# A change to a kernel

A Trainium2 kernel in Tile. Each change is traced through the code before it is run; then its result is given, and at the end why.

## The inputs

From the reference program:

~~~python
D_MODEL = 1024
BATCH = 1
SEQ = 512
DEPTH = 1
FOX_HEADS = 8
FOX_HEAD_DIM = 64
FOX_WIDTH = FOX_HEADS * FOX_HEAD_DIM
FOX_Q_BLOCK = 128
MOBA_HEADS = 8
MOBA_HEAD_DIM = 64
MOBA_WIDTH = MOBA_HEADS * MOBA_HEAD_DIM
MOBA_BLOCK = 256
MOBA_TOPK = 3
MOBA_Q_CHUNK = 16
MLSTM_HEADS = 4
MLSTM_QK_DIM = 64
MLSTM_V_DIM = 128
MLSTM_QK_WIDTH = MLSTM_HEADS * MLSTM_QK_DIM
MLSTM_V_WIDTH = MLSTM_HEADS * MLSTM_V_DIM
MLSTM_CHUNK = 64
MLSTM_CONV = 4
N_BRANCHES = 3
BRANCH_WIDTH = 512
RMS_EPS = 1e-6
NEG = -1e30
SPLIT_SIZES = (
    FOX_WIDTH, FOX_WIDTH, FOX_WIDTH, FOX_WIDTH, FOX_HEADS,
    MOBA_WIDTH, MOBA_WIDTH, MOBA_WIDTH, MOBA_WIDTH,
    2 * MLSTM_QK_WIDTH, MLSTM_V_WIDTH, MLSTM_V_WIDTH, MLSTM_V_WIDTH,
    MLSTM_HEADS, MLSTM_HEADS,
    N_BRANCHES * D_MODEL,
)
IN_WIDTH = int(sum(SPLIT_SIZES))
SPLIT_POINTS = tuple(int(v) for v in np.cumsum(SPLIT_SIZES)[:-1])
kernel_name = "hybrid_fox_moba_mlstm_gated_parallel"
_drawn_inputs = setup_inputs
def setup_inputs(seed: int = 0) -> dict:
    key = jax.random.key(seed)
    ks = jax.random.split(key, 12)
    f32 = jnp.float32
    x = jax.random.normal(ks[0], (BATCH, SEQ, D_MODEL), f32)
    norm_g = 1.0 + 0.02 * jax.random.normal(ks[1], (DEPTH, D_MODEL), f32)
    w_in = jax.random.normal(ks[2], (DEPTH, D_MODEL, IN_WIDTH), f32) * D_MODEL ** -0.5
    fox_b_f = (jnp.linspace(1.0, 4.0, FOX_HEADS, dtype=f32)[None, :]
               + 0.05 * jax.random.normal(ks[3], (DEPTH, FOX_HEADS), f32))
    mlstm_conv_w = jax.random.normal(ks[4], (DEPTH, MLSTM_CONV, 2 * MLSTM_QK_WIDTH), f32) * MLSTM_CONV ** -0.5
    mlstm_b_i = 0.1 * jax.random.normal(ks[5], (DEPTH, MLSTM_HEADS), f32)
    mlstm_b_f = (jnp.linspace(3.0, 6.0, MLSTM_HEADS, dtype=f32)[None, :]
                 + 0.05 * jax.random.normal(ks[6], (DEPTH, MLSTM_HEADS), f32))
    mlstm_head_g = 1.0 + 0.02 * jax.random.normal(ks[7], (DEPTH, MLSTM_V_WIDTH), f32)
    w_branch = jax.random.normal(ks[8], (DEPTH, N_BRANCHES, BRANCH_WIDTH, D_MODEL), f32) * BRANCH_WIDTH ** -0.5
    w_out = jax.random.normal(ks[9], (DEPTH, D_MODEL, D_MODEL), f32) * (0.5 * D_MODEL ** -0.5)
    final_norm_g = 1.0 + 0.02 * jax.random.normal(ks[10], (D_MODEL,), f32)
    return {"x": x, "norm_g": norm_g, "w_in": w_in, "fox_b_f": fox_b_f,
            "mlstm_conv_w": mlstm_conv_w, "mlstm_b_i": mlstm_b_i, "mlstm_b_f": mlstm_b_f,
            "mlstm_head_g": mlstm_head_g, "w_branch": w_branch, "w_out": w_out,
            "final_norm_g": final_norm_g}
def setup_inputs(seed=0):
    import zlib
    import numpy as np
    out = dict(_drawn_inputs(seed))
    spreads = {}
    factors = {'norm_g': 7.118, 'mlstm_b_i': 8.0, 'mlstm_head_g': 8.0, 'final_norm_g': 2.92}
    for name, (base, spread) in spreads.items():
        noise = np.random.default_rng([zlib.crc32(name.encode()), seed]).standard_normal(out[name].shape)
        drawn = base * np.exp(spread * noise) if base else spread * noise
        out[name] = __import__('jax').numpy.asarray(drawn.astype(out[name].dtype))
    for name, factor in factors.items():
        out[name] = (out[name] * factor).astype(out[name].dtype)
    return out
~~~

## The kernel

This version passes the check below.

~~~python
from contextlib import ExitStack
import concourse.bass as bass
import concourse.tile as tile
from concourse import mybir
from concourse.masks import make_identity
from concourse._compat import with_exitstack
F32 = mybir.dt.float32
F32R = mybir.dt.float32r
AF = mybir.ActivationFunctionType
ALU = mybir.AluOpType
PSUM = bass.MemoryType.PSUM
DRAM = bass.MemoryType.DRAM
P = 128
S = 512
D = 1024
NB = S // P
KD = D // P
HD = 64
BW = 512
KB = BW // P
UC = 256
EPS = 1e-6
NEG = -1e30
BIG = 3e38
W_RAW = 2
W_SPLIT = 3
AHEAD = 3
FETCH = 5
UNIT = 6 * KD * S
A_Q, A_K, A_V, A_Z, A_F = 0, 512, 1024, 1536, 2048
B_Q, B_K, B_V, B_Z = 2056, 2568, 3080, 3592
C_QK, C_V, C_O, C_Z, C_I, C_F = 4104, 4616, 5128, 5640, 6152, 6156
GATES = 6160
R_CF, R_CI, R_AF = 0, 32, 64
LO = 8
NR = R_AF + 8
@with_exitstack
def hybrid_kernel(ctx: ExitStack, tc: tile.TileContext, x, norm_g, w_in, fox_b_f, mlstm_conv_w,
                  mlstm_b_i, mlstm_b_f, mlstm_head_g, w_branch, w_out, final_norm_g, out):
    nc = tc.nc
    x, out = x[0], out[0]
    w_in_v = w_in[0].rearrange("(k p) c -> p k c", p=P)
    w_out_v = w_out[0].rearrange("(k p) c -> p k c", p=P)
    w_br_v = [w_branch[0, n].rearrange("(k p) c -> p k c", p=P) for n in range(3)]
    const = ctx.enter_context(tc.tile_pool(name="const", bufs=1))
    hn_pool = ctx.enter_context(tc.tile_pool(name="hn", bufs=1))
    wpool = ctx.enter_context(tc.tile_pool(name="w", bufs=1))
    ypool = ctx.enter_context(tc.tile_pool(name="y", bufs=1))
    ev = ctx.enter_context(tc.tile_pool(name="ev", bufs=4))
    small = ctx.enter_context(tc.tile_pool(name="small", bufs=8))
    dram = ctx.enter_context(tc.tile_pool(name="scratch", bufs=1, space=DRAM))
    ps_pj = ctx.enter_context(tc.tile_pool(name="ps_pj", bufs=3, space=PSUM))
    ps_s = ctx.enter_context(tc.tile_pool(name="ps_s", bufs=2, space=PSUM))
    ps_t = ctx.enter_context(tc.tile_pool(name="ps_t", bufs=2, space=PSUM))
    ps_o = ctx.enter_context(tc.tile_pool(name="ps_o", bufs=1, space=PSUM))
    def split(hi, lo, src, scale=1.0):
        nc.scalar.activation(hi, src, AF.Copy, scale=scale)
        if scale == 1.0:
            nc.vector.tensor_tensor(lo, src, hi.bitcast(F32), ALU.subtract)
        else:
            nc.vector.scalar_tensor_tensor(lo, src, scale, hi.bitcast(F32), op0=ALU.mult, op1=ALU.subtract)
    class Unit:
        def __init__(self, view, c0, nk=KD, pool=None):
            self.view, self.c0, self.nk, self.pool = view, c0, nk, pool
            self.halves = [None] * (nk // 4)
            self.raws = [None] * (nk // 4)
        def fetch(self, h):
            raw = wpool.tile([P, 4, UC], F32, name="w_raw", bufs=W_RAW)
            nc.sync.dma_start(raw, self.view[:, 4 * h:4 * h + 4, self.c0:self.c0 + UC])
            self.raws[h] = raw
        def load(self, h, eng=None):
            if self.halves[h] is not None:
                return
            if self.raws[h] is None:
                self.fetch(h)
            pool, bufs = (self.pool or split_pool)[0]
            raw = self.raws[h]
            hi = pool.tile([P, 4, UC], F32R, name="w_hi", bufs=bufs)
            lo = pool.tile([P, 4, UC], F32R, name="w_lo", bufs=bufs)
            nc.scalar.activation(hi, raw, AF.Copy)
            (eng or nc.vector).tensor_tensor(lo, raw, hi.bitcast(F32), ALU.subtract)
            self.halves[h] = hi, lo
    class Quarter(Unit):
        def __init__(self, c, q, pool=None):
            super().__init__(w_out_v, c * BW, 4, pool)
            self.q = q
        def fetch(self, h):
            raw = wpool.tile([P, 4, UC], F32, name="w_raw", bufs=W_RAW)
            nc.sync.dma_start(raw.rearrange("p (k a) c -> p k (a c)", k=2),
                              self.view[:, 2 * self.q:2 * self.q + 2, self.c0:self.c0 + BW])
            self.raws[h] = raw
        def wide(self):
            return [t.rearrange("p (k a) c -> p k (a c)", k=2) for t in self.halves[0]]
    split_pool = [(wpool, W_SPLIT)]
    fin_pool = []
    queue = []
    look = [1, 1]
    def ahead(u, h):
        i = queue.index((u, h))
        for w, hw in queue[i:i + look[0]]:
            w.load(hw)
        for w, hw in queue[i + look[0]:i + look[1]]:
            if w.raws[hw] is None:
                w.fetch(hw)
    def proj_cols(u, act_hi, act_lo, evac):
        banks = [ps_pj.tile([P, S], F32, name="pj") for _ in range(2)]
        for h in range(u.nk // 4):
            ahead(u, h)
            hi, lo = u.halves[h]
            for b in range(2):
                cs = slice(b * P, b * P + P)
                bank = banks[b]
                for kk in range(4):
                    k = 4 * h + kk
                    nc.tensor.matmul(bank, hi[:, kk, cs], act_hi(k), start=k == 0, stop=False)
                    nc.tensor.matmul(bank, hi[:, kk, cs], act_lo(k), start=False, stop=False)
                    nc.tensor.matmul(bank, lo[:, kk, cs], act_hi(k), start=False, stop=k == u.nk - 1)
                    if k == u.nk - 1:
                        evac(b, bank)
                    yield 3 * S
    def proj_rows(u, act_hi, act_lo, evac, per=2):
        for tp in range(NB // per):
            bank = ps_pj.tile([P, per, UC], F32, name="pj")
            for t in range(per):
                tb = per * tp + t
                reg = bank[:, t]
                ts_ = slice(tb * P, tb * P + P)
                for h in range(2):
                    ahead(u, h)
                    hi, lo = u.halves[h]
                    for kk in range(4):
                        k = 4 * h + kk
                        nc.tensor.matmul(reg, act_hi(k)[:, ts_], hi[:, kk], start=k == 0, stop=False)
                        nc.tensor.matmul(reg, act_hi(k)[:, ts_], lo[:, kk], start=False, stop=False)
                        nc.tensor.matmul(reg, act_lo(k)[:, ts_], hi[:, kk], start=False, stop=k == KD - 1)
                        if k == KD - 1 and t == per - 1:
                            evac(tp, bank)
                        yield 3 * UC
    def run(*mains):
        for m in mains:
            for _ in m:
                pass
    def weave(mains, total, side, part=1.0):
        done, at = 0, 0
        for m in mains:
            for cost in m:
                at += cost
                while done < len(side) and at * len(side) >= part * total * (done + 1):
                    side[done]()
                    done += 1
        for f in side[done:]:
            f()
    ident = const.tile([P, P], F32, name="ident")
    make_identity(nc, ident)
    mask_q = const.tile([P, P], F32, name="mask_q")
    nc.gpsimd.memset(mask_q, 0.0)
    nc.gpsimd.affine_select(out=mask_q, in_=mask_q, pattern=[[-1, P]], compare_op=ALU.is_ge,
                            fill=NEG, base=0, channel_multiplier=1)
    mask_s = const.tile([P, P], F32, name="mask_s")
    nc.gpsimd.memset(mask_s, 0.0)
    nc.gpsimd.affine_select(out=mask_s, in_=mask_s, pattern=[[1, P]], compare_op=ALU.is_ge,
                            fill=NEG, base=0, channel_multiplier=-1)
    alibi = const.tile([P, S], F32, name="alibi")
    nc.gpsimd.iota(alibi, pattern=[[1, S]], base=P - S, channel_multiplier=-1,
                   allow_small_or_imprecise_dtypes=True)
    nc.gpsimd.affine_select(out=alibi, in_=alibi, pattern=[[-1, S]], compare_op=ALU.is_ge,
                            fill=NEG, base=S - P, channel_multiplier=1)
    eps_t = const.tile([P, 1], F32, name="eps_t")
    nc.gpsimd.memset(eps_t, EPS)
    mhalf = const.tile([P, 1], F32, name="mhalf")
    nc.gpsimd.memset(mhalf, -0.5)
    ones_r = const.tile([P, P], F32R, name="ones_r")
    nc.vector.tensor_scalar(ones_r, ident, 0.0, 1.0, op0=ALU.mult, op1=ALU.add)
    h_hi = hn_pool.tile([P, KD, S], F32R, name="h_hi")
    h_lo = hn_pool.tile([P, KD, S], F32R, name="h_lo")
    hh = lambda k: h_hi[:, k]
    hl = lambda k: h_lo[:, k]
    a_col = const.tile([P, NB, 4], F32, name="a_col")
    NGV = KB + 4 * KB
    gv = const.tile([P, NGV], F32, name="gv")
    gv4 = const.tile([P, KB], F32, name="gv4")
    scr = dram.tile([16, S], F32, name="scr")
    scr_r = dram.tile([4, S], F32, name="scr_r")
    merged = hn_pool.tile([P, KD, S], F32, name="merged")
    phase = ExitStack()
    att = phase.enter_context(tc.tile_pool(name="att", bufs=1))
    def new_bias():
        return att.tile([P, S], F32, name="bias", bufs=4)
    b_f = const.tile([NR, 1], F32, name="b_f")
    nc.vector.memset(b_f, 0.0)
    w_f = const.tile([P, KD, 16], F32, name="w_f")
    ctx.enter_context(tc.manual_schedule(engines={mybir.EngineType.PE}))
    def gate_rows():
        w_fs = att.tile([P, KD, P], F32R, name="pth", bufs=2)
        nc.vector.tensor_scalar(w_fs, h_hi[:, :, S - P:S].bitcast(F32), 0.0, None, op0=ALU.mult)
        for c, r, n in ((0, R_CF, 4), (4, R_CI, 4), (8, R_AF, 8)):
            split(w_fs[:, :, r:r + n], w_fs[:, :, r + LO:r + LO + n], w_f[:, :, c:c + n])
        fps = ps_pj.tile([P, S], F32, name="pj")
        for k in range(KD):
            nc.tensor.matmul(fps, w_fs[:, k], hh(k), start=k == 0, stop=False)
            nc.tensor.matmul(fps, w_fs[:, k], hl(k), start=False, stop=k == KD - 1)
        pre, shifted, lg, ones_s = (new_bias() for _ in range(4))
        cum = ev.tile([P, S], F32, name="ev")
        nc.scalar.activation(pre, fps, AF.Copy)
        nc.sync.dma_start(shifted[0:NR], pre[LO:LO + NR])
        nc.vector.scalar_tensor_tensor(pre[0:NR], pre[0:NR], b_f, shifted[0:NR], op0=ALU.add, op1=ALU.add)
        nc.scalar.activation(lg[0:NR], pre[0:NR], AF.Abs)
        nc.scalar.activation(lg[0:NR], lg[0:NR], AF.Exp, scale=-1.0)
        nc.scalar.activation(lg[0:NR], lg[0:NR], AF.Ln, bias=1.0)
        nc.vector.scalar_tensor_tensor(lg[0:NR], pre[0:NR], 0.0, lg[0:NR], op0=ALU.min, op1=ALU.subtract)
        nc.gpsimd.memset(ones_s, 1.0)
        nc.vector.tensor_tensor_scan(cum[0:NR], ones_s[0:NR], lg[0:NR], 0.0, op0=ALU.mult, op1=ALU.add)
        af = slice(R_AF, R_AF + 8)
        nc.scalar.activation(lg[af], cum[af], AF.Copy, scale=-1.0)
        nc.sync.dma_start(scr[0:8], lg[af])
        a_row, nm, em = shifted[0:4], ones_s[0:4], lg[0:4]
        nc.scalar.activation(a_row, pre[R_CI:R_CI + 4], AF.Copy)
        nc.vector.tensor_tensor(a_row, a_row, cum[0:4], ALU.subtract)
        nc.vector.tensor_tensor_scan(nm, a_row, a_row, 0.0, op0=ALU.max, op1=ALU.max)
        nc.vector.tensor_scalar(nm, nm, -1.0, None, op0=ALU.mult)
        nc.sync.dma_start(scr[8:12], nm)
        nc.vector.tensor_tensor(em, nm, cum[0:4], ALU.subtract)
        nc.scalar.activation(em, em, AF.Exp)
        nc.sync.dma_start(scr[12:16], em)
        def columns():
            aps = ps_o.tile([P, S], F32, name="po")
            for b in range(NB):
                nc.tensor.transpose(aps[:, 4 * b:4 * b + 4], a_row[:, b * P:(b + 1) * P], ident[0:4, 0:4])
            nc.vector.tensor_copy(a_col, aps[:, 0:4 * NB].rearrange("p (b h) -> p b h", h=4))
        return columns
    def rows(e):
        return slice(HD * e, HD * e + HD), slice(HD - HD * e, P - HD * e)
    def make_q(src, scale, name):
        res = []
        for e in range(2):
            r, o = rows(e)
            t = stk.tile([P, S], F32R, name=name)
            nc.scalar.activation(t[r], src[r], AF.Copy, scale=scale)
            nc.vector.scalar_tensor_tensor(t[o], src[r], scale, t[r].bitcast(F32),
                                           op0=ALU.mult, op1=ALU.subtract)
            res.append(t)
        return res
    def make_k(src, scale, name):
        res = []
        for e in range(2):
            r, o = rows(e)
            th = stk.tile([P, S], F32R, name=name + "h")
            tl = stk.tile([P, S], F32R, name=name + "l")
            nc.scalar.activation(th[r], src[r], AF.Copy, scale=scale)
            nc.vector.scalar_tensor_tensor(tl[r], src[r], scale, th[r].bitcast(F32),
                                           op0=ALU.mult, op1=ALU.subtract)
            nc.sync.dma_start(th[o].bitcast(F32), th[r].bitcast(F32))
            nc.sync.dma_start(tl[o].bitcast(F32), tl[r].bitcast(F32))
            res.append((th, tl))
        return res
    def silu2(bank, tag="zs"):
        z = att.tile([P, S], F32, name=tag, bufs=4)
        t = ev.tile([P, S], F32, name="ev")
        nc.scalar.activation(t, bank, AF.Tanh, scale=0.5)
        nc.vector.scalar_tensor_tensor(z, t, 1.0, bank, op0=ALU.add, op1=ALU.mult)
        return z
    def new_y():
        return (ypool.tile([P, S], F32R, name="y_hi", bufs=6),
                ypool.tile([P, S], F32R, name="y_lo", bufs=6))
    class Group:
        def __init__(self, g, cq, ck, cv, cz, bias, ys):
            self.g, self.bias, self.ys = g, bias, ys
            self.q, self.k, self.z = [], [], []
            self.u = {n: Unit(w_in_v, c + g * UC) for n, c in (("q", cq), ("k", ck), ("v", cv), ("z", cz))}
        def units(self, order):
            return [self.u[n] for n in order]
        def mains(self, order):
            return [getattr(self, "proj_" + n)() for n in order]
        def proj_q(self):
            def evac(b, bank):
                self.q += make_q(bank, HD ** -0.5, "sq_")
            yield from proj_cols(self.u["q"], hh, hl, evac)
        def proj_k(self):
            def evac(b, bank):
                self.k += make_k(bank, 1.0, "sk_")
            yield from proj_cols(self.u["k"], hh, hl, evac)
        def proj_z(self):
            yield from proj_cols(self.u["z"], hh, hl, lambda b, bank: self.z.append(silu2(bank)))
        def proj_v(self):
            self.v = att.tile([P, NB, 2, 2 * P], F32R, name="v", bufs=2)
            def evac(tp, bank):
                src = bank.rearrange("p t (r a b) -> p (t r) a b", r=2, b=HD)
                v = self.v[:, 2 * tp:2 * tp + 2].rearrange("p t r c -> p (t r) c")
                hi = v.rearrange("p r (a b) -> p r a b", b=HD)[:, :, 0:4:3, :]
                lo = v[:, :, HD:3 * HD].rearrange("p r (a b) -> p r a b", b=HD)
                nc.scalar.activation(hi, src, AF.Copy)
                nc.vector.tensor_tensor(lo, src, hi.bitcast(F32), ALU.subtract)
            yield from proj_rows(self.u["v"], hh, hl, evac)
        def scores(self, n):
            h, half = divmod(n, 2)
            if half == 0:
                self.bt = self.bias(4 * self.g + h)
            whole, diag = self.bt
            kh, kl = self.k[h]
            self.pr[n] = []
            for i in (2 * half, 2 * half + 1):
                w = (i + 1) * P
                sp = ps_s.tile([P, S], F32, name="sp")
                qs = self.q[h][:, i * P:(i + 1) * P]
                nc.tensor.matmul(sp[:, :w], qs, kh[:, :w], start=True, stop=False)
                nc.tensor.matmul(sp[:, :w], qs, kl[:, :w], start=False, stop=True)
                pr = (att.tile([P, S], F32, name="pr", bufs=2) if half else
                      att.tile([P, 2 * P], F32, name="pr0", bufs=2))
                nmax = small.tile([P, 1], F32, name="nmax")
                if diag is None:
                    nc.vector.tensor_tensor_reduce(pr[:, :w], sp[:, :w], whole[:, S - w:S], -1.0, BIG,
                                                   ALU.add, ALU.min, nmax)
                else:
                    dmax = small.tile([P, 1], F32, name="dmax") if i else nmax
                    ds_ = slice(w - P, w)
                    nc.vector.tensor_tensor_reduce(pr[:, ds_], sp[:, ds_], diag[:, ds_], -1.0, BIG,
                                                   ALU.add, ALU.min, dmax)
                    if i:
                        nc.vector.tensor_tensor_reduce(pr[:, :w - P], sp[:, :w - P], whole[:, :w - P], -1.0,
                                                       dmax, ALU.add, ALU.min, nmax)
                den = small.tile([P, 1], F32, name="den")
                nc.scalar.activation(pr[:, :w], pr[:, :w], AF.Exp, bias=nmax, scale=-1.0, accum_out=den)
                rden = small.tile([P, 1], F32, name="rden")
                nc.vector.reciprocal(rden, den)
                nc.scalar.activation(pr[:, :w], pr[:, :w], AF.Copy, scale=rden)
                self.pr[n].append(pr)
        def transposes(self, n):
            half = n % 2
            pth = att.tile([P, NB, 2 * P], F32R, name="pth", bufs=2)
            ptl = att.tile([P, NB, 2 * P], F32R, name="ptl", bufs=2)
            for ii, pr in enumerate(self.pr.pop(n)):
                i = 2 * half + ii
                tp = ps_t.tile([P, S], F32, name="pt")
                for j in range(i + 1):
                    nc.tensor.transpose(tp[:, j * P:(j + 1) * P], pr[:, j * P:(j + 1) * P], ident)
                cs = slice(ii * P, ii * P + P)
                split(pth[:, 0:i + 1, cs], ptl[:, 0:i + 1, cs],
                      tp[:, :(i + 1) * P].rearrange("p (j q) -> p j q", q=P))
            self.pt[n] = pth, ptl
        def values(self, n):
            h, half = divmod(n, 2)
            p, e = divmod(h, 2)
            pth, ptl = self.pt.pop(n)
            if half == 0:
                self.po = ps_o.tile([P, S], F32, name="po")
            po = self.po
            last = 2 * half + 1
            for j in range(last + 1):
                o0 = P if j == last else 0
                reg = po[:, half * 2 * P + o0:(half + 1) * 2 * P]
                vj = self.v[:, j, p, e * P:e * P + P]
                nc.tensor.matmul(reg, vj, pth[:, j, o0:], start=j == 0, stop=False)
                nc.tensor.matmul(reg, vj, ptl[:, j, o0:], start=False, stop=j == last)
            if half == 1:
                r, o = rows(e)
                if e == 0:
                    self.comb = ev.tile([P, S], F32, name="ev")
                comb = self.comb
                nc.scalar.activation(comb[r], po[o], AF.Copy)
                nc.vector.tensor_tensor(comb[r], po[r], comb[r], ALU.add)
                if e == 1:
                    nc.vector.scalar_tensor_tensor(comb, comb, 0.5, self.z[p], op0=ALU.mult, op1=ALU.mult)
                    y = new_y()
                    split(y[0], y[1], comb)
                    self.ys.append(y)
        def side(self):
            self.pr, self.pt = {}, {}
            steps = []
            for n in range(10):
                if n < 8:
                    steps.append(lambda n=n: self.scores(n))
                if 0 < n < 9:
                    steps.append(lambda n=n: self.transposes(n - 1))
                if n > 1:
                    steps.append(lambda n=n: self.values(n - 2))
            return steps
    def row_bcast(row):
        t = new_bias()
        nc.sync.dma_start(t, scr[row:row + 1, :].partition_broadcast(P))
        return t
    def add_mask(t, mask):
        d = new_bias()
        nc.gpsimd.tensor_tensor(d.rearrange("p (a b) -> p a b", b=P), t.rearrange("p (a b) -> p a b", b=P),
                                mask[:, None, :].to_broadcast([P, NB, P]), ALU.add)
        return d
    def fox_bias(h):
        whole = row_bcast(h)
        return whole, add_mask(whole, mask_q)
    def moba_bias(h):
        t = new_bias()
        nc.gpsimd.tensor_scalar(t, alibi, 2.0 ** -(h + 1), None, op0=ALU.mult)
        return t, None
    class Merge:
        def __init__(self, n, ys, emit):
            self.ys, self.emit = ys, emit
            self.g = [Unit(w_in_v, GATES + n * D + u * UC) for u in range(D // UC)]
            self.b = [Unit(w_br_v[n], u * UC, KB) for u in range(D // UC)]
        def units(self):
            return [u for pair in zip(self.g, self.b) for u in pair]
        def main(self):
            for u in range(D // UC):
                ts_ = []
                def gate(b, bank):
                    t = ev.tile([P, S], F32, name="ev")
                    nc.scalar.activation(t, bank, AF.Tanh, scale=0.5)
                    ts_.append(t)
                yield from proj_cols(self.g[u], hh, hl, gate)
                yield from proj_cols(self.b[u], lambda k: self.ys[k][0], lambda k: self.ys[k][1],
                                     lambda b, bank: self.emit(2 * u + b, ts_[b], bank))
    def emit_first(d, t, b):
        nc.vector.scalar_tensor_tensor(merged[:, d], t, 1.0, b, op0=ALU.add, op1=ALU.mult)
    def emit_add(d, t, b):
        nc.vector.scalar_tensor_tensor(t, t, 1.0, b, op0=ALU.add, op1=ALU.mult)
        nc.vector.tensor_tensor(merged[:, d], merged[:, d], t, ALU.add)
    class Mlstm:
        def __init__(self, ys):
            self.ys = ys
            self.q, self.k, self.v, self.o, self.z = [], [], [], [], []
            self.u = {n + str(i): Unit(w_in_v, c + i * UC) for i in range(2)
                      for n, c in (("x", C_QK), ("v", C_V), ("o", C_O), ("z", C_Z))}
        def units(self, order):
            return [self.u[n] for n in order]
        def mains(self, order):
            return [getattr(self, "proj_" + n[0])(int(n[1])) for n in order]
        def proj_x(self, i):
            def evac(b, bank):
                blk = 2 * i + b
                wv = lambda j: gv[:, KB + j * KB + blk:KB + j * KB + blk + 1]
                acc = ev.tile([P, S], F32, name="ev")
                nc.scalar.activation(acc, bank, AF.Copy, scale=wv(3))
                for j in (2, 1, 0):
                    sh = 3 - j
                    nc.vector.scalar_tensor_tensor(acc[:, sh:], bank[:, :S - sh], wv(j), acc[:, sh:],
                                                   op0=ALU.mult, op1=ALU.add)
                t = ev.tile([P, S], F32, name="ev")
                nc.scalar.activation(t, acc, AF.Tanh, scale=0.5)
                nc.vector.scalar_tensor_tensor(acc, t, 1.0, acc, op0=ALU.add, op1=ALU.mult)
                if i == 0:
                    self.q += make_k(acc, 0.5, "sk_")
                else:
                    self.k += make_q(acc, 0.5 * HD ** -0.5, "sq_")
            yield from proj_cols(self.u[f"x{i}"], hh, hl, evac)
        def proj_v(self, i):
            v = att.tile([P, NB, 2, 2 * P], F32R, name="v", bufs=2)
            self.v.append(v)
            def evac(tp, bank):
                vt = v[:, 2 * tp:2 * tp + 2].rearrange("p t r c -> p (t r) c")
                split(vt[:, :, 0:P], vt[:, :, P:2 * P], bank.rearrange("p t (r c) -> p (t r) c", r=2))
            yield from proj_rows(self.u[f"v{i}"], hh, hl, evac)
        def proj_o(self, i):
            def evac(b, bank):
                t = att.tile([P, S], F32, name="so", bufs=4)
                nc.scalar.activation(t, bank, AF.Tanh, scale=0.5)
                self.o.append(t)
            yield from proj_cols(self.u[f"o{i}"], hh, hl, evac)
        def proj_z(self, i):
            yield from proj_cols(self.u[f"z{i}"], hh, hl, lambda b, bank: self.z.append(silu2(bank)))
        def weights(self, m):
            h, j = divmod(m, NB)
            if j == 0:
                self.nmb = row_bcast(8 + h)
                self.nmd = add_mask(self.nmb, mask_s)
            nmb, nmd = self.nmb, self.nmd
            qh, ql = self.q[h]
            t0 = j * P
            n = S - t0
            ks = self.k[h][:, t0:t0 + P]
            sp = ps_s.tile([P, S], F32, name="sp")
            nc.tensor.matmul(sp[:, :n], ks, qh[:, t0:], start=True, stop=False)
            nc.tensor.matmul(sp[:, :n], ks, ql[:, t0:], start=False, stop=True)
            w = att.tile([P, S], F32, name="pr", bufs=2)
            bias = a_col[:, j, h:h + 1]
            nc.scalar.activation(w[:, 0:P], nmd[:, t0:t0 + P], AF.Exp, bias=bias)
            if n > P:
                nc.scalar.activation(w[:, P:n], nmb[:, t0 + P:], AF.Exp, bias=bias)
            nc.vector.tensor_tensor(w[:, :n], sp[:, :n], w[:, :n], ALU.mult)
            wh = att.tile([P, S], F32R, name="pth", bufs=2)
            wl = att.tile([P, S], F32R, name="ptl", bufs=2)
            split(wh[:, :n], wl[:, :n], w[:, :n])
            self.w[m] = wh, wl
            if j == 0:
                self.sum = ev.tile([P, S], F32, name="ev")
                nc.gpsimd.tensor_copy(self.sum, w)
            else:
                nc.vector.tensor_tensor(self.sum[:, t0:], self.sum[:, t0:], w[:, :n], ALU.add)
            if j == NB - 1:
                self.sums[h] = (att.tile([P, S], F32R, name="sum_h"), att.tile([P, S], F32R, name="sum_l"))
                split(self.sums[h][0], self.sums[h][1], self.sum)
        def values(self, m):
            h, j = divmod(m, NB)
            t0 = j * P
            n = S - t0
            wh, wl = self.w.pop(m)
            if j == 0:
                self.num = ps_o.tile([P, S], F32, name="po")
            num = self.num
            v = self.v[h // 2]
            vh, vl = v[:, j, h % 2, 0:P], v[:, j, h % 2, P:2 * P]
            nc.tensor.matmul(num[:, t0:], vh, wh[:, :n], start=j == 0, stop=False)
            nc.tensor.matmul(num[:, t0:], vh, wl[:, :n], start=False, stop=False)
            nc.tensor.matmul(num[:, t0:], vl, wh[:, :n], start=False, stop=j == NB - 1)
            if j == NB - 1:
                den = ps_t.tile([P, S], F32, name="pt")
                sh, sl = self.sums.pop(h)
                nc.tensor.matmul(den, ones_r, sh, start=True, stop=False)
                nc.tensor.matmul(den, ones_r, sl, start=False, stop=True)
                nc.scalar.activation(self.dall[32 * h:32 * h + 32], den[32 * h:32 * h + 32], AF.Abs)
                u = self.o[h]
                nc.vector.scalar_tensor_tensor(u, u, 1.0, num, op0=ALU.add, op1=ALU.mult)
                sq = ev.tile([P, S], F32, name="ev")
                nc.scalar.activation(sq, u, AF.Square, scale=0.5)
                self.sq = (att.tile([P, S], F32R, name="pth", bufs=2),
                           att.tile([P, S], F32R, name="ptl", bufs=2))
                split(self.sq[0], self.sq[1], sq)
        def squares(self, h):
            ms = ps_t.tile([P, S], F32, name="pt")
            nc.tensor.matmul(ms, ones_r, self.sq[0], start=True, stop=False)
            nc.tensor.matmul(ms, ones_r, self.sq[1], start=False, stop=True)
            hr = slice(32 * h, 32 * h + 32)
            nc.scalar.activation(self.msall[hr], ms[hr], AF.Copy, scale=1.0 / P)
        def finish(self):
            dall = self.dall
            em_all = new_bias()
            for h in range(4):
                nc.sync.dma_start(em_all[32 * h:32 * h + 32], scr[12 + h:13 + h].partition_broadcast(32))
            nc.vector.tensor_tensor(dall, dall, em_all, ALU.max)
            nc.vector.scalar_tensor_tensor(dall, dall, EPS, dall, op0=ALU.mult, op1=ALU.mult)
            nc.vector.tensor_tensor(dall, dall, self.msall, ALU.add)
            nc.scalar.activation(dall, dall, AF.Sqrt)
            nc.vector.reciprocal(dall, dall)
            for h in range(4):
                nc.sync.dma_start(scr_r[h:h + 1], dall[32 * h:32 * h + 1])
            for h in range(4):
                u = self.o[h]
                r = new_bias()
                nc.sync.dma_start(r, scr_r[h:h + 1].partition_broadcast(P))
                nc.vector.scalar_tensor_tensor(u, u, gv4[:, h:h + 1], self.z[h], op0=ALU.mult, op1=ALU.mult)
                nc.vector.tensor_tensor(u, u, r, ALU.mult)
                y = new_y()
                split(y[0], y[1], u)
                self.ys.append(y)
        def side(self):
            self.w, self.sums = {}, {}
            def start():
                self.dall, self.msall = new_bias(), new_bias()
                self.weights(0)
            steps = [start]
            for m in range(4 * NB):
                h, j = divmod(m, NB)
                if m + 1 < 4 * NB:
                    steps.append(lambda m=m: self.weights(m + 1))
                steps.append(lambda m=m: self.values(m))
                if j == 1 and h:
                    steps.append(lambda h=h: self.squares(h - 1))
            steps += [lambda: None] * 2
            steps.append(lambda: self.squares(3))
            steps.append(self.finish)
            return steps
    ys_a, ys_b, ys_c = [], [], []
    fox = [Group(g, A_Q, A_K, A_V, A_Z, fox_bias, ys_a) for g in range(2)]
    moba = [Group(g, B_Q, B_K, B_V, B_Z, moba_bias, ys_b) for g in range(2)]
    mlstm = Mlstm(ys_c)
    merge_a = Merge(0, ys_a, emit_first)
    merge_c = Merge(2, ys_c, emit_add)
    m_order = ("o0", "o1", "v0", "z0", "x0", "x1", "v1", "z1")
    out_q = [[Quarter(c, q, fin_pool if c == 0 or q == 3 else None) for q in range(4)] for c in range(2)]
    def emit_last(d, t, b):
        emit_add(d, t, b)
        split(m_hi[:, d], m_lo[:, d], merged[:, d], 0.5)
    merge_b = Merge(1, ys_b, emit_last)
    order = (fox[0].units("vqkz") + fox[1].units("vzqk") + mlstm.units(m_order) + merge_a.units()
              + moba[0].units("vqkz") + moba[1].units("vzqk") + merge_c.units())
    mb = merge_b.units()
    order += mb[:4] + out_q[0][:1] + mb[4:6] + out_q[0][1:2] + mb[6:7] + out_q[0][2:3] + mb[7:] + out_q[0][3:]
    order += out_q[1]
    queue += [(u, h) for u in order for h in range(u.nk // 4)]
    def prologue():
        with tc.tile_pool(name="init", bufs=1) as init:
            first, second = fox[0].u["v"], fox[0].u["q"]
            warm = init.tile([P, 1], F32, name="warm")
            idle = init.tile([P, S], F32R, name="idle")
            nc.vector.memset(idle.bitcast(F32), 0.0)
            spin = ps_pj.tile([P, S], F32, name="pj")
            def keep_busy(n):
                for _ in range(n):
                    nc.tensor.matmul(spin, idle[:, 0:P], idle, start=True, stop=True)
            keep_busy(18)
            g_in = init.tile([P, D], F32, name="g_in")
            xs = [init.tile([P, D], F32, name=f"x{t}") for t in range(NB)]
            for t in range(NB):
                nc.sync.dma_start(xs[t], x[t * P:(t + 1) * P])
                if t == 0:
                    nc.sync.dma_start(g_in, norm_g[0].partition_broadcast(P))
                if t < 2:
                    first.fetch(t)
            for h in range(2):
                second.fetch(h)
            gr = init.tile([NGV, P], F32, name="gr")
            nc.sync.dma_start(w_f[:, :, 0:4], w_in_v[:, :, C_F:C_F + 4])
            nc.sync.dma_start(w_f[:, :, 4:8], w_in_v[:, :, C_I:C_I + 4])
            nc.sync.dma_start(w_f[:, :, 8:16], w_in_v[:, :, A_F:A_F + 8])
            nc.sync.dma_start(b_f[R_CF:R_CF + 4], mlstm_b_f.rearrange("o h -> h o"))
            nc.sync.dma_start(b_f[R_CI:R_CI + 4], mlstm_b_i.rearrange("o h -> h o"))
            nc.sync.dma_start(b_f[R_AF:R_AF + 8], fox_b_f.rearrange("o h -> h o"))
            nc.sync.dma_start(gr[0:KB], mlstm_head_g[0].rearrange("(k p) -> k p", p=P))
            nc.sync.dma_start(gr[KB:NGV], mlstm_conv_w[0].rearrange("j (k p) -> (j k) p", p=P))
            ss = init.tile([P, NB], F32, name="ss")
            rstd = init.tile([P, NB], F32, name="rstd")
            def square(t):
                sq = merged[:, 2 * t:2 * t + 2].rearrange("p a b -> p (a b)")
                nc.scalar.activation(sq, xs[t], AF.Square, accum_out=ss[:, t:t + 1])
            def normalise(t):
                st, rt = ss[:, t:t + 1], rstd[:, t:t + 1]
                nc.vector.tensor_scalar(st, st, 1.0 / D, EPS, op0=ALU.mult, op1=ALU.add)
                nc.gpsimd.tensor_tensor(rt, st, mhalf, ALU.pow)
                for c in range(2):
                    hs = slice(c * BW, (c + 1) * BW)
                    nc.vector.scalar_tensor_tensor(xs[t][:, hs], xs[t][:, hs], rt, g_in[:, hs],
                                                   op0=ALU.mult, op1=ALU.mult)
            def transpose(t):
                cs = slice(t * P, (t + 1) * P)
                for kp, (pool, name) in enumerate(((ps_t, "pt"), (ps_s, "sp"))):
                    tp = pool.tile([P, S], F32, name=name)
                    for kk in range(4):
                        k = 4 * kp + kk
                        nc.tensor.transpose(tp[:, kk * P:(kk + 1) * P], xs[t][:, k * P:(k + 1) * P], ident)
                    ks_ = slice(4 * kp, 4 * kp + 4)
                    split(h_hi[:, ks_, cs], h_lo[:, ks_, cs], tp.rearrange("p (k q) -> p k q", q=P))
            proj = fox[0].proj_v()
            def halves_of(n):
                for _ in range(n * KD // 2):
                    next(proj)
            with tc.manual_schedule(engines={mybir.EngineType.Activation, mybir.EngineType.DVE,
                                             mybir.EngineType.Pool}):
                nc.scalar.activation(warm, eps_t, AF.Square)
                square(0)
                normalise(0)
                first.load(0)
                transpose(0)
                keep_busy(2)
                square(1)
                normalise(1)
                halves_of(1)
                first.load(1)
                transpose(1)
                square(2)
                halves_of(1)
                normalise(2)
                square(3)
                halves_of(1)
                normalise(3)
                transpose(2)
                halves_of(1)
                transpose(3)
                second.load(0)
                halves_of(2)
                second.load(1)
                look[:] = AHEAD, FETCH
            gps = ps_o.tile([P, S], F32, name="po")
            nc.tensor.transpose(gps[:, 0:NGV], gr, ident[0:NGV, 0:NGV])
            nc.vector.tensor_copy(gv, gps[:, 0:NGV])
            nc.vector.tensor_scalar(gv4, gv[:, 0:KB], 0.25, None, op0=ALU.mult)
            run(proj)
    prologue()
    stk = phase.enter_context(tc.tile_pool(name="stk", bufs=4))
    a_columns = gate_rows()
    run(*fox[0].mains("qkz"))
    a_columns()
    weave(fox[1].mains("vzqk"), 4 * UNIT, fox[0].side(), 0.85)
    weave(mlstm.mains(m_order), 8 * UNIT, fox[1].side(), 0.6)
    weave([merge_a.main()] + moba[0].mains("vqkz"), 10 * UNIT, mlstm.side(), 0.75)
    weave(moba[1].mains("vzqk"), 4 * UNIT, moba[0].side(), 0.85)
    weave([merge_c.main()], 6 * UNIT, moba[1].side())
    phase.close()
    fin = ctx.enter_context(tc.tile_pool(name="fin", bufs=1))
    fin_pool.append((fin, 4))
    m_hi = fin.tile([P, KD, S], F32R, name="m_hi")
    m_lo = fin.tile([P, KD, S], F32R, name="m_lo")
    xr = fin.tile([P, NB, D], F32, name="xr")
    nc.sync.dma_start(xr, x.rearrange("(t p) d -> p t d", p=P))
    g_bc = fin.tile([P, D], F32, name="g_bc")
    nc.sync.dma_start(g_bc, final_norm_g.partition_broadcast(P))
    run(merge_b.main())
    fss = fin.tile([P, NB, 2], F32, name="fss")
    frs = fin.tile([P, NB], F32, name="frs")
    def out_block(c, tb):
        ts_ = slice(tb * P, tb * P + P)
        bank = ps_pj.tile([P, BW], F32, name="pj")
        for q, w in enumerate(out_q[c]):
            if tb == 0:
                ahead(w, 0)
            hi, lo = w.wide()
            for kk in range(2):
                k = 2 * q + kk
                nc.tensor.matmul(bank, m_hi[:, k, ts_], hi[:, kk], start=k == 0, stop=False)
                nc.tensor.matmul(bank, m_hi[:, k, ts_], lo[:, kk], start=False, stop=False)
                nc.tensor.matmul(bank, m_lo[:, k, ts_], hi[:, kk], start=False, stop=k == KD - 1)
        xt = xr[:, tb, c * BW:(c + 1) * BW]
        nc.vector.tensor_tensor(xt, bank, xt, ALU.add)
        sq = ev.tile([P, S], F32, name="ev")
        nc.scalar.activation(sq, xt, AF.Square, scale=D ** -0.5, accum_out=fss[:, tb, c:c + 1])
        yt = ev.tile([P, S], F32, name="ev") if c else xt
        nc.vector.tensor_tensor(yt, xt, g_bc[:, c * BW:(c + 1) * BW], ALU.mult)
        y_out[c, tb] = yt
    y_out = {}
    def out_rows(tb):
        s1 = frs[:, tb:tb + 1]
        nc.vector.scalar_tensor_tensor(s1, fss[:, tb, 0:1], fss[:, tb, 1:2], eps_t, op0=ALU.add, op1=ALU.add)
        nc.gpsimd.tensor_tensor(s1, s1, mhalf, ALU.pow)
        rows_ = slice(tb * P, tb * P + P)
        for c, eng in ((0, nc.sync), (1, nc.scalar)):
            yt = y_out[c, tb]
            if c:
                nc.scalar.activation(yt, yt, AF.Copy, scale=s1)
            else:
                nc.vector.tensor_scalar(yt, yt, s1, None, op0=ALU.mult)
            eng.dma_start(out[rows_, c * BW:(c + 1) * BW], yt)
    for c in range(2):
        for tb in range(NB):
            out_block(c, tb)
            if c == 0 and tb == 1:
                out_q[1][2].load(0)
            if c:
                out_rows(tb)
_INS = ['x', 'norm_g', 'w_in', 'fox_b_f', 'mlstm_conv_w', 'mlstm_b_i', 'mlstm_b_f', 'mlstm_head_g',
        'w_branch', 'w_out', 'final_norm_g']
_OUTS = [((1, 512, 1024), 'float32')]
def kernel(**inputs):
    import numpy as _np
    import concourse.bacc as _bacc
    import concourse.tile as _tile
    from concourse import mybir as _mybir
    from concourse.bass_utils import run_bass_kernel_spmd as _run
    nc = _bacc.Bacc("TRN2", target_bir_lowering=False, num_devices=1)
    arrays, args = {}, []
    for name in _INS:
        a = _np.ascontiguousarray(inputs[name])
        arrays[f"in_{name}_dram"] = a
        args.append(nc.dram_tensor(f"in_{name}_dram", a.shape, _mybir.dt.from_np(a.dtype), kind="ExternalInput").ap())
    for i, (shape, dtype) in enumerate(_OUTS):
        dt = _mybir.dt.from_np(_np.dtype(dtype))
        args.append(nc.dram_tensor(f"out_{i}_dram", shape, dt, kind="ExternalOutput").ap())
    with _tile.TileContext(nc) as tc:
        hybrid_kernel(tc, *args)
    r = _run(nc, [arrays], core_ids=[0])
    return r.results[0]["out_0_dram"]
~~~

## The check

Each version is built for the chip and then run in the instruction-level simulator with its race detector on. The run must end, and the outputs must be finite and agree with the reference within bounds. A version can fail by a data race, a semaphore race, a deadlock, NaN or inf, wrong values, a read of memory that it has not written, or a refusal by the build. The simulator fills memory that was never written with NaN and refuses most reads of bytes that still belong to an earlier tile. Tile gives a tile its slot at its first write; tiles of one tag take their slots in the order in which the code first writes them, while other ready work may be reordered; a deadlock over slots is found when the kernel is built. The race detector takes semaphore waits and drains, with what follows from them, as order. Queue order serves between TensorE's matmuls and transposes, except in the row-tile case below; on another engine it does not order a compute instruction's write after an earlier compute instruction's read, whatever the distance. It also counts as data races, when nothing orders them, two engines on one PSUM bank and 32-partition quadrant, reads included; two matmuls from different row tiles of one tiling mode into one bank and quadrant; and two Pool instructions in which different Q7 cores both read or both write the same 16 partitions, the cores being counted from each operand's start partition. A wait on an engine's compute instruction covers its earlier compute instructions. Most reads of SBUF or PSUM bytes last written under another tensor's name are refused, padding included.

## Change 1, to the kernel above

~~~diff
--- before.py
+++ after.py
@@ -193,7 +193,7 @@
     def gate_rows():
         w_fs = att.tile([P, KD, P], F32R, name="pth", bufs=2)
         nc.vector.tensor_scalar(w_fs, h_hi[:, :, S - P:S].bitcast(F32), 0.0, None, op0=ALU.mult)
-        for c, r, n in ((0, R_CF, 4), (4, R_CI, 4), (8, R_AF, 8)):
+        for c, r, n in ((4, R_CF, 4), (0, R_CI, 4), (8, R_AF, 8)):
             split(w_fs[:, :, r:r + n], w_fs[:, :, r + LO:r + LO + n], w_f[:, :, c:c + n])
         fps = ps_pj.tile([P, S], F32, name="pj")
         for k in range(KD):
@@ -580,24 +580,34 @@
             warm = init.tile([P, 1], F32, name="warm")
             idle = init.tile([P, S], F32R, name="idle")
             nc.vector.memset(idle.bitcast(F32), 0.0)
-            spin = ps_pj.tile([P, S], F32, name="pj")
+            spin = ps_s.tile([P, S], F32, name="sp")
             def keep_busy(n):
                 for _ in range(n):
                     nc.tensor.matmul(spin, idle[:, 0:P], idle, start=True, stop=True)
-            keep_busy(18)
-            g_in = init.tile([P, D], F32, name="g_in")
             xs = [init.tile([P, D], F32, name=f"x{t}") for t in range(NB)]
+            g8, sel = init.tile([KD, P], F32, name="g8"), init.tile([KD, KD, P], F32R, name="sel")
+            g8h, g8l = (init.tile([KD, P], F32R, name=f"g8{c}") for c in "hl")
+            nc.scalar.dma_start(g8, norm_g[0].rearrange("(k p) -> k p", p=P))
             for t in range(NB):
                 nc.sync.dma_start(xs[t], x[t * P:(t + 1) * P])
-                if t == 0:
-                    nc.sync.dma_start(g_in, norm_g[0].partition_broadcast(P))
                 if t < 2:
                     first.fetch(t)
+            g_in = [ps_o.tile([P, BW], F32, name="po"), ps_pj.tile([P, BW], F32, name="pj")]
+            def spread(c):
+                for kk in range(4):
+                    k = 4 * c + kk
+                    reg = g_in[c][:, kk * P:(kk + 1) * P]
+                    nc.tensor.matmul(reg, sel[:, k], g8h, start=True, stop=False)
+                    nc.tensor.matmul(reg, sel[:, k], g8l, start=False, stop=True)
+            keep_busy(5)
+            spread(0)
+            keep_busy(2)
+            spread(1)
+            keep_busy(1)
             for h in range(2):
                 second.fetch(h)
-            gr = init.tile([NGV, P], F32, name="gr")
-            nc.sync.dma_start(w_f[:, :, 0:4], w_in_v[:, :, C_F:C_F + 4])
-            nc.sync.dma_start(w_f[:, :, 4:8], w_in_v[:, :, C_I:C_I + 4])
+            gr = merged[0:NGV, KD - 1, 0:P]
+            nc.sync.dma_start(w_f[:, :, 0:8], w_in_v[:, :, C_I:C_I + 8])
             nc.sync.dma_start(w_f[:, :, 8:16], w_in_v[:, :, A_F:A_F + 8])
             nc.sync.dma_start(b_f[R_CF:R_CF + 4], mlstm_b_f.rearrange("o h -> h o"))
             nc.sync.dma_start(b_f[R_CI:R_CI + 4], mlstm_b_i.rearrange("o h -> h o"))
@@ -607,7 +617,7 @@
             ss = init.tile([P, NB], F32, name="ss")
             rstd = init.tile([P, NB], F32, name="rstd")
             def square(t):
-                sq = merged[:, 2 * t:2 * t + 2].rearrange("p a b -> p (a b)")
+                sq = merged[:, 0:2].rearrange("p a b -> p (a b)")
                 nc.scalar.activation(sq, xs[t], AF.Square, accum_out=ss[:, t:t + 1])
             def normalise(t):
                 st, rt = ss[:, t:t + 1], rstd[:, t:t + 1]
@@ -615,7 +625,7 @@
                 nc.gpsimd.tensor_tensor(rt, st, mhalf, ALU.pow)
                 for c in range(2):
                     hs = slice(c * BW, (c + 1) * BW)
-                    nc.vector.scalar_tensor_tensor(xs[t][:, hs], xs[t][:, hs], rt, g_in[:, hs],
+                    nc.vector.scalar_tensor_tensor(xs[t][:, hs], xs[t][:, hs], rt, g_in[c],
                                                    op0=ALU.mult, op1=ALU.mult)
             def transpose(t):
                 cs = slice(t * P, (t + 1) * P)
@@ -633,6 +643,8 @@
             with tc.manual_schedule(engines={mybir.EngineType.Activation, mybir.EngineType.DVE,
                                              mybir.EngineType.Pool}):
                 nc.scalar.activation(warm, eps_t, AF.Square)
+                nc.vector.tensor_copy(sel, ident[0:KD, 0:KD, None].to_broadcast([KD, KD, P]))
+                split(g8h, g8l, g8)
                 square(0)
                 normalise(0)
                 first.load(0)
~~~

### Trace

1. The hunks, in diff order.
   - `gate_rows`: the `w_f` source columns of R_CF and R_CI swap (4 and 0).
   - Prologue, PSUM: `spin` moves from tag "pj" (3 slots) to "sp" (2 slots).
   - Prologue, SBUF: `g_in` leaves SBUF. New tiles are `g8` [8,128], `sel` [8,8,128] and `g8h`/`g8l` [8,128]. `g8` is loaded from `norm_g` on the scalar queue.
   - `g_in` becomes two PSUM tiles, "po" and "pj", filled by `spread(c)`. `keep_busy(18)` becomes 5, 2 and 1 around the two `spread` calls.
   - `gr` becomes `merged[0:NGV, KD - 1, 0:P]`, and two `w_f` DMAs become one.
   - `square` always uses `merged[:, 0:2]`.
   - `normalise` reads `g_in[c]`.
   - In the manual block, after `warm`: `nc.vector.tensor_copy(sel, ...)` and `split(g8h, g8l, g8)`.

2. Gate columns. C_I = 6152 and C_F = 6156, so `w_in_v[:, :, C_I:C_I + 8]` covers 6152..6159. `w_f` columns 0:4 hold the input gate and 4:8 the forget gate. The loop now takes c = 4 for R_CF and c = 0 for R_CI. The biases go by row (`b_f[R_CF...]`, `b_f[R_CI...]`) and are unchanged. Columns 8:16 still hold A_F. This closes.

3. `spin` in "sp". Its first write is the first `keep_busy(5)` matmul and its last is `keep_busy(2)` after `transpose(0)`. `transpose(0)` needs one "sp" tile, which takes the second slot. `transpose(1)` needs a third tile, which takes `spin`'s slot once the PE has passed `keep_busy(2)`, earlier in PE order. No cycle arises.

4. "pj" and "po" slots. "pj" has 3: `g_in[1]` takes one at `spread(1)`, and `proj_v` writes two banks in all (NB / per = 2). The next "pj" tile, `fps`, comes after `run(proj)`, when `normalise(3)` has been issued. "po" has 1: `g_in[0]`, then `gps`, written after the block, so it waits only for `normalise(3)`, which does not depend on `gps`. PSUM stays 3+2+2+1 = 8 banks. This closes.

5. The arithmetic of `spread`. With `sel[p, k, m] = ident[p, k]`, the matmul gives out[m, n] = sum over p of ident[p, k]·g8h[p, n] = g8h[k, n], on all 128 output partitions. For c = 0, kk = 0..3 gives k = 0..3 in columns 0:128 up to 384:512. For c = 1, k = 4..7. Each region's `start=True` clears the bits of the bank. Is an open group harmed? The previous region has already had its `stop=True` matmul, and the clearing touches bits, not data, as the Trainium skill's page "PSUM — Partial Sum Buffer" states. The values would be right if `sel`, `g8h` and `g8l` held their contents.

6. Who writes those operands before the read? `spread` is a plain function and emits its matmuls when it is called. The calls run in this order:
   - the `g8` load on the scalar queue;
   - the `xs[t]` and `first.fetch` DMAs;
   - `keep_busy(5)`, then `spread(0)`, `keep_busy(2)`, `spread(1)`, `keep_busy(1)`;
   - `second.fetch`, `gr`, `w_f` and the bias DMAs;
   - definitions of `square`, `normalise`, `transpose` and `proj`;
   - only then the block with `nc.vector.tensor_copy(sel, ...)` and `split(g8h, g8l, g8)`.

   The first `spread(0)` matmul is `nc.tensor.matmul(reg, sel[:, k], g8h, ...)` with k = 0. At that point nothing has written `sel` or `g8h`. The second matmul reads `g8l`, also unwritten. The middle trip (k = 4, first of `spread(1)`) and the last (k = 7) are the same.

7. Can the ordering machinery turn the later writes into producers? Dependencies come from each tile's access history as instructions are emitted. A matmul emitted before the copy finds no earlier write of `sel`, so it gets no read-after-write edge. The copy finds the matmul as an earlier reader, so its edge runs the other way: the write waits for the read. The PE is under `tc.manual_schedule(engines={mybir.EngineType.PE})`, opened before `prologue()`, so PE order follows the code and `spread(0)` directly follows five idle matmuls. The manual block on DVE and Activation only fixes the order within those engines; it does not place their copies before an already emitted PE instruction.

8. Could an earlier write cover those bytes? `sel`, `g8h` and `g8l` are fresh names in the `init` pool, and the only memset there is on `idle`. `g8` is filled by DMA, but the matmuls do not read `g8`; they read its split halves. No line closes the suspicion of step 6. Eight regions of gain come from memory without a writer.

9. The failure form. A tile gets its slot at its first write, and here the first access is a read. Whether the builder objects to the missing slot or the simulator meets bytes never written, the cause is a read before any write. If execution went on, NaN would travel from `g_in[c]` through `normalise` into `xs[t]`, but the read comes before that.

10. `gr` in `merged`. NGV = 4 + 16 = 20 rows and 128 columns of k = 7. `square` writes only `merged[:, 0:2]`, which is disjoint. `gr[0:KB]` and `gr[KB:NGV]` together fill all 20 rows before `transpose(gps[:, 0:NGV], gr, ...)`. `emit_first` overwrites d = 7 much later, as a tracked write after a read. The repeated `square` writes are dead data on one engine, tracked as well. This closes.

11. `normalise` operands. `scalar_tensor_tensor` takes `xs` from SBUF, `rt` as a pointer scalar and `g_in[c]` from PSUM. That is one PSUM tensor input, which VectorE allows. The output is SBUF. Legal.

12. Space. `init` loses 4096 + 512 bytes and gains 512 + 4096 + 1024, a growth of 1024 bytes. Its main tiles now sum to 16384 + 2048 + 512 + 4096 + 1024 = 24064 bytes plus a few small ones. After it closes, `stk` takes 3 names × 4 × 2048 = 24576 bytes at the same point in the code, plus none of `init`. The small tiles (`warm`, `ss`, `rstd`) pad to 32 bytes each, about 24160 in all, so `init` stays below `stk`. This closes.

13. Weighing. Slots, gate columns, gain layout, operand rules and space hold. The one fault lies in the order of code: the `spread` matmuls are emitted ahead of the only writers of `sel`, `g8h` and `g8l`, with dependency edges pointing the wrong way. It is met on every schedule, at the sixth PE matmul of the prologue. The forecast is a read of memory never written. A build-time complaint about the unplaced tile, or a stall on its slot, is the less likely face of the same fault.

Verdict before the run: it reads memory that it has not written, or goes out of bounds (chance of passing: 3 in 100).

### Result

The version read memory that it had not written, or went out of bounds.

~~~text
RuntimeError: Attempt to read data for sbuf tensor sel_141 (id: 28) accessed memory that's uninitialized
~~~

## Trying a fix

Step 6 found this fault. The message's `sel` (printed as sel_141, id 28) is the stationary operand of the first matmul of `spread(0)`, called above the only writers of `sel`, `g8h` and `g8l`. Those writers have to come ahead of `spread`, which keeps the interleaved PE order.

~~~diff
--- before.py
+++ after.py
@@ -600,4 +600,6 @@
                     nc.tensor.matmul(reg, sel[:, k], g8h, start=True, stop=False)
                     nc.tensor.matmul(reg, sel[:, k], g8l, start=False, stop=True)
+            nc.vector.tensor_copy(sel, ident[0:KD, 0:KD, None].to_broadcast([KD, KD, P]))
+            split(g8h, g8l, g8)
             keep_busy(5)
             spread(0)
@@ -644,6 +646,4 @@
                                              mybir.EngineType.Pool}):
                 nc.scalar.activation(warm, eps_t, AF.Square)
-                nc.vector.tensor_copy(sel, ident[0:KD, 0:KD, None].to_broadcast([KD, KD, P]))
-                split(g8h, g8l, g8)
                 square(0)
                 normalise(0)
~~~

All three operands now have writers before their matmuls, so Tile adds waits of the PE on them. `ident` and the load of `g8` are emitted earlier still, so no cycle arises. No tile or byte is added. The remaining risk is a fault hidden so far: the two PSUM gain tiles, or the 8-row matmuls sharing banks with later work. Every `spread` matmul starts at partition 0, and the slots were recounted as sufficient, so a pass is likely. Chance of passing: 88 in 100.

The patched version passed the check.

The run confirms that with the writers of `sel`, `g8h` and `g8l` ahead of `spread(0)` the version passes the check; it was not run on a chip. The patch cures the fault and adds only the waits that the data need. It gives up the fixed place of the copy and the split in the DVE and Activation order of the manual block. No other place needs mending, and neither hunk was tested alone.

## Why change 1 failed

The language tracks read-after-write from each tile's access history, so a writer emitted after its reader can only be held behind it, as a write after a read. Before the change `g_in` was filled by a DMA that stood above `normalise`, and `idle` had its memset above `keep_busy`, so every reader found a writer.

On a chip (not run) the matmuls would take whatever SBUF held, so the gains in `g_in[c]`, and with them `h_hi` and `h_lo`, would be wrong: the harm follows from the code.

The trace in hindsight. The forecast was right. Step 6 decided it by listing the emission order, and step 7 added why the edge cannot point the other way; both hold. Recounted: five idle matmuls put the `sel` read sixth on PE; `init` loses 4608 bytes and gains 5632, net 1024; 24064 plus 96 is 24160, below the 24576 of `stk`; NGV is 20. The result settles the doubt left in steps 9 and 13: the build placed `sel` and produced a program, and the simulator refused the read. The pass of the patched version, which keeps the slots, `gr` in `merged` and the swapped gate columns, supports steps 2 to 4 and 10 to 12.

To carry over. When a change replaces a loaded tile with one computed by a helper, compare where the helper is called with where its operands are first written in the code: under Tile a writer emitted after the reader is ordered behind it, never before it.
